# A change to a kernel

A Trainium2 kernel in Tile. Each change is traced through the code before it is run; then its result is given, and at the end why.

## The inputs

From the reference program:

~~~python
D_MODEL = 1024
BATCH = 1
SEQ = 256
DEPTH = 4
N_MIXERS = 3
SB_HEADS = 16
SB_HEAD_DIM = D_MODEL // SB_HEADS
SB_Q_BLOCK = 128
CONV_WIDTH = 3
GLA_HEADS = 4
GLA_DK = D_MODEL // 2
GLA_DV = D_MODEL
GLA_DK_HEAD = GLA_DK // GLA_HEADS
GLA_DV_HEAD = GLA_DV // GLA_HEADS
GLA_GATE_RANK = 16
GLA_GATE_NORMALIZER = 16.0
GLA_CHUNK = 64
D_FF = 4 * D_MODEL
RMS_EPS = 1e-6
kernel_name = "hybrid_sb_conv_gla_sqrelu_sandwich"
_drawn_inputs = setup_inputs
def setup_inputs(seed: int = 0) -> dict:
    key = jax.random.key(seed)
    ks = jax.random.split(key, 16)
    n_sb = (DEPTH + 2) // 3
    n_conv = (DEPTH + 1) // 3
    n_gla = DEPTH // 3
    f32 = jnp.float32
    def nrm(k, shape, scale):
        return jax.random.normal(k, shape, f32) * scale
    d_in_gla = 2 * GLA_DK + 2 * GLA_DV + GLA_GATE_RANK
    return {
        "x": nrm(ks[0], (BATCH, SEQ, D_MODEL), 1.0),
        "norm_gains": 1.0 + nrm(ks[1], (DEPTH, 4, D_MODEL), 0.02),
        "sb_w_qkv": nrm(ks[2], (n_sb, D_MODEL, 3 * D_MODEL), D_MODEL ** -0.5),
        "sb_w_o": nrm(ks[3], (n_sb, D_MODEL, D_MODEL), D_MODEL ** -0.5),
        "conv_w_in": nrm(ks[4], (n_conv, D_MODEL, 3 * D_MODEL), D_MODEL ** -0.5),
        "conv_w": nrm(ks[5], (n_conv, CONV_WIDTH, D_MODEL), CONV_WIDTH ** -0.5),
        "conv_w_out": nrm(ks[6], (n_conv, D_MODEL, D_MODEL), D_MODEL ** -0.5),
        "gla_w_in": nrm(ks[7], (n_gla, D_MODEL, d_in_gla), D_MODEL ** -0.5),
        "gla_w_gate_up": nrm(ks[8], (n_gla, GLA_GATE_RANK, GLA_DK), GLA_GATE_RANK ** -0.5),
        "gla_b_gate": nrm(ks[9], (n_gla, GLA_DK), 0.1),
        "gla_head_norm": 1.0 + nrm(ks[10], (n_gla, GLA_HEADS, GLA_DV_HEAD), 0.02),
        "gla_w_o": nrm(ks[11], (n_gla, GLA_DV, D_MODEL), GLA_DV ** -0.5),
        "ffn_w_up": nrm(ks[12], (DEPTH, D_MODEL, D_FF), D_MODEL ** -0.5),
        "ffn_w_down": nrm(ks[13], (DEPTH, D_FF, D_MODEL), D_FF ** -0.5),
    }
def setup_inputs(seed=0):
    import zlib
    import numpy as np
    out = dict(_drawn_inputs(seed))
    spreads = {}
    factors = {'gla_b_gate': 2.887, 'gla_head_norm': 6.915}
    for name, (base, spread) in spreads.items():
        noise = np.random.default_rng([zlib.crc32(name.encode()), seed]).standard_normal(out[name].shape)
        drawn = base * np.exp(spread * noise) if base else spread * noise
        out[name] = __import__('jax').numpy.asarray(drawn.astype(out[name].dtype))
    for name, factor in factors.items():
        out[name] = (out[name] * factor).astype(out[name].dtype)
    return out
~~~

## The kernel

This version passes the check below.

~~~python
from contextlib import ExitStack
import numpy as np
import concourse.bass as bass
import concourse.tile as tile
from concourse import mybir
from concourse._compat import with_exitstack
F32 = mybir.dt.float32
F32R = mybir.dt.float32r
I32 = mybir.dt.int32
AF = mybir.ActivationFunctionType
ALU = mybir.AluOpType
PSUM = bass.MemoryType.PSUM
P = 128
D = 1024
UNIT = 1024
KT = D // P
SEQ = 256
NT = SEQ // P
DFF = 4096
DEPTH = 4
EPS = 1e-6
NEG = -1.0e30
LEVELS = [64, 32, 16, 8, 4, 2, 1]
HEADS = 4
NP = 8
C_ID, C_TRI, C_MSK, C_A = 0, 128, 256, 512
C_END = C_A + 16 * 128
M_LEV, M_DIAG, M_END = 0, 7 * 64, 7 * 64 + 128
def shape_constants():
    cf = np.zeros((P, C_END), np.float32)
    i = np.arange(P)
    cf[:, C_ID:C_ID + P] = np.eye(P)
    cf[:, C_TRI:C_TRI + P] = np.where(i[:, None] >= i[None, :], -1.0, 0.0)
    cf[:, C_MSK:C_MSK + P] = np.where(i[:, None] >= i[None, :], NEG, 0.0)
    cf[:, C_MSK + P:C_MSK + 2 * P] = cf[:, C_MSK:C_MSK + P]
    ci = np.zeros((P, M_END), np.int32)
    j, t = i[:, None], i[None, :]
    for n, s in enumerate(LEVELS):
        mid = (t // (2 * s)) * (2 * s) + s
        up = (t >= mid) & (j >= mid) & (j <= t)
        low = (t < mid) & (j > t) & (j < mid)
        for c in (C_A, C_A + 8 * P):
            cf[:, c + n * P:c + (n + 1) * P] = (up | low).astype(np.float32)
        uppers = i[(i // s) % 2 == 1]
        same = (i[:, None] // (2 * s)) == (uppers[None, :] // (2 * s))
        lower = ((i // s) % 2 == 0)[:, None]
        ci[:, M_LEV + n * 64:M_LEV + (n + 1) * 64] = (same & lower).astype(np.int32)
    cf[:, C_A + 7 * P:C_A + 8 * P] = (j > t).astype(np.float32)
    cf[:, C_A + 15 * P:C_A + 16 * P] = (j <= t).astype(np.float32)
    ci[:, M_DIAG:M_DIAG + P] = np.eye(P, dtype=np.int32)
    return cf, ci
@with_exitstack
def hybrid_kernel(ctx: ExitStack, tc: tile.TileContext, x, norm_gains, sb_w_qkv, sb_w_o,
                  conv_w_in, conv_w, conv_w_out, gla_w_in, gla_w_gate_up, gla_b_gate,
                  gla_head_norm, gla_w_o, ffn_w_up, ffn_w_down, const_f, const_i, out,
                  phases=None, LA=6, RAW=5, RING=9, SLOTS=20, HP=400, AP=200, EP=200, XP=-40, TP=(400, -80),
                  F1=5.9, F2=1.3, G0=2.0, G1=2.0, LAG=1, PS=2,
                  DEC=([(0, 0), (0, 1), (0, 2), (0, 3), (1, 3), (1, 0)], [(1, 1), (1, 2)])):
    nc = tc.nc
    all_phases = []
    for l in range(DEPTH):
        all_phases += [(("sb", "conv", "gla")[l % 3], l), ("ffn", l)]
    if phases is None:
        phases = all_phases
    def pool(name, bufs, **kw):
        return ctx.enter_context(tc.tile_pool(name=name, bufs=bufs, **kw))
    cp = pool("const", 1)
    rawp = pool("raw", RAW)
    hip = pool("hi", RING)
    lop = pool("lo", RING)
    slots = pool("slots", SLOTS)
    smp = pool("sm", 16)
    accp = pool("accp", 4, space=PSUM)
    cnt = [0]
    def nm(s):
        cnt[0] += 1
        return f"{s}{cnt[0]}"
    def T(pl, shape, dt, tag):
        return pl.tile(shape, dt, tag=tag, name=nm(tag))
    def small(n=1):
        return T(smp, [P, 8], F32, "sm")[:, 0:n]
    def acc_tile():
        return T(accp, [P, 1024], F32, "acc")
    def wk_tile():
        return acc_tile()[:, 0:512]
    def slot(shape=(P, 1024), dt=F32):
        return T(slots, list(shape), dt, "s")
    def scratch():
        return slot()
    def mm(o, l, r, start, stop):
        nc.tensor.matmul(out=o, lhsT=l, rhs=r, start=start, stop=stop, skip_group_check=True)
    nc.scalar.preload_act_table_set("natural_log_exp_and_others")
    h = []
    xv = x.rearrange("b (t p) d -> (b t) p d", p=P)
    for t in range(NT):
        ht = T(cp, [P, D], F32, f"h{t}")
        h.append(ht)
    for cs in (slice(0, 512), slice(512, D)):
        nc.sync.dma_start(out=h[0][:, cs], in_=xv[0][:, cs])
    cfl = T(cp, [P, C_A], F32, "cf")
    nc.scalar.dma_start(out=cfl[:, 0:P], in_=const_f[:, 0:P])
    ident = cfl[:, C_ID:C_ID + P]
    cr = T(cp, [P, C_A], F32R, "cr")
    ident_r, tri_r, msk_r = cr[:, C_ID:C_ID + P], cr[:, C_TRI:C_TRI + P], cr[:, C_MSK:C_MSK + 2 * P]
    mones = T(cp, [P, P], F32, "mones")
    nc.vector.memset(mones, -1.0)
    ones_r = T(cp, [P, P], F32R, "onesr")
    nc.vector.tensor_copy(out=ones_r, in_=mones)
    mhalf = T(cp, [P, 8], F32, "mhalf")
    nc.vector.memset(mhalf, -0.5)
    plan = []
    index = {}
    def add(key, w, k0, n, c0, b):
        a = UNIT // b
        for j in range(n // a):
            index[(key, j)] = len(plan)
            plan.append(((key, j), rows(w, k0 + j * a, a, c0, b), b))
    def rows(w, k0, n, c0, c):
        return w[k0 * P:(k0 + n) * P, c0:c0 + c].rearrange("(a p) c -> p a c", p=P)
    XG = 2
    for kind, l in phases:
        if kind == "ffn":
            for g in range(8):
                if g < XG:
                    if g == 0:
                        for j in range(4):
                            for gg in range(XG):
                                add((l, "up", gg, j), ffn_w_up[l], 2 * j, 2, 512 * gg, 512)
                else:
                    for k in range(2):
                        add((l, "up", g, k), ffn_w_up[l], 0, 8, 512 * g + 256 * k, 256)
                if g >= 2:
                    add((l, "dn", g - 2), ffn_w_down[l], 4 * (g - 2), 4, 0, 1024)
            for g in (6, 7):
                add((l, "dn", g), ffn_w_down[l], 4 * g, 4, 0, 1024)
        elif kind == "sb":
            w = sb_w_qkv[l // 3]
            add((l, "v"), w, 0, 8, 2048, 1024)
            for g in range(4):
                add((l, "q", g), w, 0, 8, 256 * g, 256)
                add((l, "k", g), w, 0, 8, 1024 + 256 * g, 256)
            add((l, "o"), sb_w_o[l // 3], 0, 8, 0, 1024)
        elif kind == "conv":
            w = conv_w_in[0]
            add((l, "b"), w, 0, 8, 0, 1024)
            for g in range(4):
                add((l, "c", g), w, 0, 8, 1024 + 256 * g, 256)
                add((l, "u", g), w, 0, 8, 2048 + 256 * g, 256)
            add((l, "o"), conv_w_out[0], 0, 8, 0, 1024)
        else:
            w = gla_w_in[0]
            add((l, "v"), w, 0, 8, 1024, 1024)
            for i in range(2):
                for g in range(2):
                    add((l, "qk"[i], g), w, 0, 8, 512 * i + 256 * g, 256)
            add((l, "g"), w, 0, 8, 2048, 1024)
            add((l, "o"), gla_w_o[0], 0, 8, 0, 1024)
    ready = {}
    emitted = [0]
    def emit_upto(n):
        while emitted[0] < min(n, len(plan)):
            key, view, b = plan[emitted[0]]
            raw = T(rawp, [P, UNIT], F32, "raw")
            nc.sync.dma_start(out=raw.rearrange("p (a b) -> p a b", b=b), in_=view)
            hi = T(hip, [P, UNIT], F32R, "hi")
            lo = T(lop, [P, UNIT], F32R, "lo")
            for j in range(PS):
                cs = slice(j * UNIT // PS, (j + 1) * UNIT // PS)
                nc.scalar.copy(out=hi[:, cs], in_=raw[:, cs])
                nc.vector.tensor_tensor(out=lo[:, cs], in0=raw[:, cs], in1=hi[:, cs].bitcast(F32), op=ALU.subtract)
            ready[key] = (hi.rearrange("p (a b) -> p a b", b=b), lo.rearrange("p (a b) -> p a b", b=b))
            emitted[0] += 1
    def need(key, j=0):
        emit_upto(index[(key, j)] + 1 + LA)
        return ready[(key, j)]
    gains = {}
    def gain(l, i, eng=None):
        if (l, i) not in gains:
            gt = slot()
            (eng or nc.sync).dma_start(out=gt, in_=norm_gains[l:l + 1, i, :].broadcast_to([P, D]))
            gains[(l, i)] = gt
        return gains[(l, i)]
    def split(hi, lo, src):
        nc.scalar.copy(out=hi, in_=src)
        nc.vector.tensor_tensor(out=lo, in0=src, in1=hi.bitcast(F32), op=ALU.subtract)
    def rstd_of(ss, n=1, more=None):
        r = small(n)
        v = small(n)
        if more is None:
            nc.gpsimd.tensor_scalar(out=v, in0=ss, scalar1=EPS, scalar2=None, op0=ALU.add)
        else:
            nc.gpsimd.tensor_scalar(out=v, in0=ss, scalar1=more, scalar2=EPS, op0=ALU.add, op1=ALU.add)
        nc.gpsimd.tensor_tensor(out=r, in0=v, in1=mhalf[:, 0:n], op=ALU.pow)
        return r
    def sumsq(src):
        ss = small()
        nc.scalar.activation(out=scratch()[:, 0:src.shape[1]], in_=src, func=AF.Square, scale=1.0 / 32.0, accum_out=ss)
        return ss
    def add_norm(accs, l, i, t, dst=None):
        g = gain(l, i)
        ag = scratch()
        ss = []
        c = 0
        for a in accs:
            cs = slice(c, c + a.shape[1])
            c += a.shape[1]
            ss.append(sumsq(a))
            nc.vector.tensor_tensor(out=ag[:, cs], in0=a, in1=g[:, cs], op=ALU.mult)
        r = rstd_of(ss[0], 1, *ss[1:])
        for n, cs in enumerate([slice(0, D)] if dst is None else [slice(0, 512), slice(512, D)]):
            nc.vector.scalar_tensor_tensor(out=h[t][:, cs], in0=ag[:, cs], scalar=r, in1=h[t][:, cs], op0=ALU.mult, op1=ALU.add)
            if dst is not None:
                (nc.sync, nc.scalar)[n].dma_start(out=dst[:, cs], in_=h[t][:, cs])
    xt = T(cp, [P, KT, 2, SEQ], F32R, "xt")
    xth, xtl = xt[:, :, 0, :], xt[:, :, 1, :]
    def transposes(src, dst, n):
        for j in range(n):
            nc.tensor.transpose(out=dst[:, j * P:(j + 1) * P], in_=src[:, j * P:(j + 1) * P], identity=ident)
    def pre_norm(l, i, t, first=False):
        g = gain(l, i)
        xn = scratch()
        if first:
            r = rstd_of(sumsq(h[t][:, 0:512]), 1, sumsq(h[t][:, 512:D]))
        else:
            ss = sumsq(h[t])
            nc.vector.tensor_tensor(out=xn, in0=h[t], in1=g, op=ALU.mult)
            r = rstd_of(ss)
        for half in range(2):
            cs = slice(half * 512, (half + 1) * 512)
            xh = xn[:, cs]
            if first:
                nc.vector.scalar_tensor_tensor(out=xh, in0=h[t][:, cs], scalar=r, in1=g[:, cs], op0=ALU.mult, op1=ALU.mult)
            else:
                nc.vector.tensor_scalar(out=xh, in0=xh, scalar1=r, scalar2=None, op0=ALU.mult)
        return xn
    def turned(xn, t):
        w = acc_tile()
        transposes(xn, w, 8)
        return banks(w)
    def spread(ws, t):
        for half, w in enumerate(ws):
            wv = w.rearrange("p (a b) -> p a b", b=P)
            sl = (slice(None), slice(4 * half, 4 * half + 4), slice(t * P, (t + 1) * P))
            split(xth[sl], xtl[sl], wv)
    def banks(acc):
        return [acc[:, 0:512], acc[:, 512:1024]]
    def x_stat(acc, lh, ll, units, first, last):
        for _ in x_stat_steps(acc, lh, ll, units, first, last):
            pass
    def x_stat_steps(acc, lh, ll, units, first, last):
        nk = len(units)
        for k, ws in enumerate(units):
            st, sp = first and k == 0, last and k == nk - 1
            for n, (wh, wl) in enumerate(ws):
                mm(acc[n], lh[k], wh, st, False)
            for n, (wh, wl) in enumerate(ws):
                mm(acc[n], lh[k], wl, False, False)
            for n, (wh, wl) in enumerate(ws):
                mm(acc[n], ll[k], wh, False, sp)
            yield 0.65 * len(ws)
    def xs(t):
        ts = slice(t * P, (t + 1) * P)
        return [xth[:, k, ts] for k in range(KT)], [xtl[:, k, ts] for k in range(KT)]
    def wide(key, j):
        hi, lo = need(key, j)
        return [(hi[:, 0, n * 512:(n + 1) * 512], lo[:, 0, n * 512:(n + 1) * 512]) for n in range(2)]
    def x_proj_steps(acc, t, key):
        lh, ll = xs(t)
        for j in range(KT):
            yield from x_stat_steps(banks(acc), lh[j:], ll[j:], [wide(key, j)], j == 0, j == KT - 1)
    def x_proj(t, key):
        acc = acc_tile()
        for _ in x_proj_steps(acc, t, key):
            pass
        return acc
    def w_stat_steps(o, key):
        for k in range(KT):
            hi, lo = need(key, k // 4)
            for j in range(2):
                cs = slice(j * P, (j + 1) * P)
                bank = o[:, j * 512:(j + 1) * 512]
                mm(bank, hi[:, k % 4, cs], xt[:, k, :, :].rearrange("p c s -> p (c s)"), k == 0, False)
                mm(bank[:, SEQ:2 * SEQ], lo[:, k % 4, cs], xth[:, k, :], False, k == KT - 1)
            yield 0.69
    def w_stat(o, key):
        for _ in w_stat_steps(o, key):
            pass
    def parts_of(o):
        v = o.rearrange("p (j c s) -> p j c s", j=2, c=2)
        return v[:, :, 0, :], v[:, :, 1, :]
    def pair(ap):
        return ap.rearrange("p (a b) -> p a b", b=SEQ)
    def w_sum(o, out, small_out, scale=None):
        lead, small_ = parts_of(o)
        if scale is None:
            nc.scalar.copy(out=pair(small_out), in_=small_)
            nc.vector.tensor_tensor(out=pair(out), in0=lead, in1=pair(small_out), op=ALU.add)
        else:
            nc.scalar.activation(out=pair(small_out), in_=small_, func=AF.Copy, scale=scale)
            nc.vector.scalar_tensor_tensor(out=pair(out), in0=lead, scalar=scale, in1=pair(small_out),
                                           op0=ALU.mult, op1=ALU.add)
    class Fill:
        def __init__(self, *gens):
            self.gens = list(gens)
        def __call__(self, us=None):
            while self.gens and (us is None or us > 0.15):
                try:
                    us_ = next(self.gens[0])
                    if us is not None:
                        us -= us_
                except StopIteration:
                    self.gens.pop(0)
    def u_pair():
        return slot((P, 4, SEQ), F32R), slot((P, 4, SEQ), F32R)
    def out_proj_steps(l, us, finish):
        for t in range(NT):
            acc = acc_tile()
            ts = slice(t * P, (t + 1) * P)
            for j in range(KT):
                yield from x_stat_steps(banks(acc), [us[j // 4][0][:, j % 4, ts]], [us[j // 4][1][:, j % 4, ts]],
                                        [wide((l, "o"), j)], j == 0, j == KT - 1)
            finish([acc], t)
    def out_proj(l, us, finish):
        Fill(out_proj_steps(l, us, finish))()
    def ffn(l, finish, final=False):
        us = {}
        accs = [None, None]
        parts = {}
        def up_x():
            prs = [u_pair() for _ in range(XG)]
            for g in range(XG):
                us[g] = prs[g]
            for t in range(NT):
                acc = acc_tile()
                lh, ll = xs(t)
                for k in range(4):
                    un = [need((l, "up", g, k)) for g in range(XG)]
                    ws = [[(hi[:, a, :], lo[:, a, :]) for hi, lo in un] for a in range(2)]
                    x_stat(banks(acc), lh[2 * k:], ll[2 * k:], ws, k == 0, k == 3)
                r = scratch()
                nc.scalar.activation(out=r, in_=acc, func=AF.Relu)
                s = scratch()
                nc.vector.tensor_tensor(out=s, in0=r, in1=r, op=ALU.mult)
                w = acc_tile()
                transposes(s, w, 8)
                for g in range(XG):
                    sl = (slice(None), slice(0, 4), slice(t * P, (t + 1) * P))
                    split(us[g][0][sl], us[g][1][sl], banks(w)[g].rearrange("p (a b) -> p a b", b=P))
        def up_w(g):
            us[g] = u_pair()
            for k in range(2):
                w = acc_tile()
                w_stat(w, (l, "up", g, k))
                ys = scratch()
                y, s = ys[:, 0:512], ys[:, 512:1024]
                w_sum(w, y, s)
                nc.vector.scalar_tensor_tensor(out=s, in0=y, scalar=0.0, in1=y, op0=ALU.max, op1=ALU.mult)
                split(us[g][0][:, 2 * k:2 * k + 2, :].rearrange("p a b -> p (a b)"),
                      us[g][1][:, 2 * k:2 * k + 2, :].rearrange("p a b -> p (a b)"), s)
        def down(g, ts_):
            for k in range(4):
                for t in ts_:
                    if accs[t] is None:
                        accs[t] = acc_tile()
                        parts[t] = banks(accs[t])
                        if final and t == NT - 1:
                            parts[t][1] = acc_tile()[:, 0:512]
                    sl = slice(t * P, (t + 1) * P)
                    x_stat(parts[t], [us[g][0][:, k, sl]], [us[g][1][:, k, sl]], [wide((l, "dn", g), k)],
                           g == 0 and k == 0, g == 7 and k == 3)
        up_x()
        for g in range(XG, 8):
            up_w(g)
            if g >= 2:
                down(g - 2, (0, 1))
        for t in range(NT):
            if final and t == NT - 1:
                for n in range(2):
                    for g in (6, 7):
                        for k in range(4):
                            sl = slice(t * P, (t + 1) * P)
                            x_stat(parts[t][n:], [us[g][0][:, k, sl]], [us[g][1][:, k, sl]],
                                   [wide((l, "dn", g), k)[n:n + 1]], False, g == 7 and k == 3)
            else:
                down(6, (t,))
                down(7, (t,))
            finish(parts[t] if final and t == NT - 1 else [accs[t]], t)
    def sb(l, finish):
        qpad = []
        for i in range(4):
            q = slot((P, 2, 2, SEQ), F32R)
            nc.gpsimd.memset(q.bitcast(F32), 0.0)
            qpad.append(q)
        vs = []
        if l == 0:
            accs = [acc_tile() for _ in range(NT)]
            gens = [x_proj_steps(accs[t], t, (l, "v")) for t in range(NT)]
            for j in range(KT + LAG):
                for t in range(NT):
                    if 0 <= j - LAG * t < KT:
                        next(gens[t])
        for t in range(NT):
            acc = accs[t] if l == 0 else x_proj(t, (l, "v"))
            v = slot()
            if t == 0:
                nc.vector.tensor_copy(out=v, in_=acc)
            else:
                nc.scalar.copy(out=v, in_=acc)
            vs.append(v)
        us = [u_pair(), u_pair()]
        def qk_steps(g, res):
            w = acc_tile()
            yield from w_stat_steps(w, (l, "q", g))
            qs = []
            ys = scratch()
            wv = pair(ys[:, 0:512])
            with tc.high_priority(offset=EP):
                w_sum(w, ys[:, 0:512], ys[:, 512:1024])
                for j in range(2):
                    q = qpad[(2 * g + j) % 4]
                    for hd in range(2):
                        rs = slice(64 * hd, 64 * hd + 64)
                        nc.scalar.activation(out=q[rs, 0, hd, :], in_=wv[rs, j, :], func=AF.Copy, scale=0.125)
                        nc.vector.scalar_tensor_tensor(out=q[rs, 1, hd, :], in0=wv[rs, j, :], scalar=0.125,
                                                       in1=q[rs, 0, hd, :].bitcast(F32), op0=ALU.mult, op1=ALU.subtract)
                    qs.append(q)
            w = acc_tile()
            yield from w_stat_steps(w, (l, "k", g))
            k = slot((P, 2, 512), F32R)
            ys = scratch()
            with tc.high_priority(offset=EP):
                w_sum(w, ys[:, 0:512], ys[:, 512:1024])
                split(k[:, 0, :], k[:, 1, :], ys[:, 0:512])
            res[g] = (qs, k)
        def logits(pairs):
            res = []
            for q, k in pairs:
                z = acc_tile()
                z0, z1 = z[:, 0:512], z[:, 512:768]
                z0v = z0.rearrange("p (a b) -> p a b", b=SEQ)
                mm(z0v[:, :, 0:P], ident_r, msk_r.rearrange("p (a b) -> p a b", b=P), True, False)
                mm(z1, ident_r, msk_r, True, False)
                for a, b in ((0, 0), (0, 1), (1, 0)):
                    mm(z0, k[:, a, 0:P], q[:, b, :, :].rearrange("p a b -> p (a b)"), False, False)
                for a, b in ((0, 0), (0, 1), (1, 0)):
                    mm(z1, k[:, a, P:2 * P], q[:, b, :, P:2 * P], False, False)
                res.append((z, scratch()[:, 0:768], scratch()[:, 0:768], slot((P, 768), F32R), slot((P, 768), F32R)))
            for z, a, sp, sh, sl in res:
                nc.scalar.activation(out=a, in_=z[:, 0:768], func=AF.Abs)
            for z, a, sp, sh, sl in res:
                nc.scalar.activation(out=a, in_=a, func=AF.Exp, scale=-1.0)
            for z, a, sp, sh, sl in res:
                nc.scalar.activation(out=a, in_=a, func=AF.Ln, bias=1.0)
                nc.vector.scalar_tensor_tensor(out=sp, in0=z[:, 0:768], scalar=0.0, in1=a, op0=ALU.max, op1=ALU.add)
            for z, a, sp, sh, sl in res:
                nc.scalar.copy(out=sh, in_=sp)
                nc.vector.tensor_tensor(out=sl, in0=sp, in1=sh.bitcast(F32), op=ALU.subtract)
            return [(z, sh, sl) for z, a, sp, sh, sl in res]
        def suffix(zs):
            wts = []
            for z, sh, sl in zs:
                z0, z1 = z[:, 0:512], z[:, 512:768]
                z0v = z0.rearrange("p (a b) -> p a b", b=SEQ)
                for n, s in enumerate((sh, sl)):
                    s1 = s[:, 512:768]
                    mm(z1, tri_r, s1, False, n == 1)
                    mm(z0, tri_r, s[:, 0:512], False, False)
                    mm(z0v[:, :, P:2 * P], ones_r, s1.rearrange("p (a b) -> p a b", b=P), False, n == 1)
                wt = scratch()[:, 0:768]
                nc.scalar.activation(out=wt, in_=z[:, 0:768], func=AF.Exp)
                wts.append((z, wt))
            return wts
        def mixed(pr, zw):
            z, wt = zw
            o = z[:, 768:1024]
            for hd in range(2):
                rows_ = slice(64 * hd, 64 * hd + 64)
                vc = slice(pr * P + 64 * hd, pr * P + 64 * hd + 64)
                mm(o[rows_, 0:SEQ], vs[0][:, vc], wt[:, hd * SEQ:(hd + 1) * SEQ], True, False)
                mm(o[rows_, P:SEQ], vs[1][:, vc], wt[:, 512 + hd * P:512 + (hd + 1) * P], False, True)
            split(us[pr // 4][0][:, pr % 4, :], us[pr // 4][1][:, pr % 4, :], o)
        rest_of_constants()
        qkv = {}
        Fill(qk_steps(0, qkv))()
        proj = out_proj_steps(l, us, finish)
        for g in range(4):
            qs, k = qkv[g]
            fill = Fill(qk_steps(g + 1, qkv)) if g < 3 else Fill(proj)
            with tc.high_priority(offset=AP):
                zs = logits([(qs[0], k[:, :, 0:SEQ]), (qs[1], k[:, :, SEQ:512])])
            fill(F1)
            with tc.high_priority(offset=XP):
                ws = suffix(zs)
            fill(F2)
            with tc.high_priority(offset=AP):
                mixed(2 * g, ws[0])
            fill(None if g < 3 else 0)
            with tc.high_priority(offset=AP):
                mixed(2 * g + 1, ws[1])
        fill()
    def conv(l, finish):
        cw = T(cp, [P, 3, KT], F32, "cw")
        nc.gpsimd.dma_start(out=cw, in_=conv_w[0].rearrange("i (k p) -> p i k", p=P))
        bt = [slot((P, 4, SEQ)) for _ in range(2)]
        bs = []
        for t in range(NT):
            acc = x_proj(t, (l, "b"))
            b = scratch()
            nc.scalar.copy(out=b, in_=acc)
            bs.append(b)
        def turn(t):
            for half in range(2):
                w = wk_tile()
                transposes(bs[t][:, half * 512:], w, 4)
                nc.vector.tensor_copy(out=bt[half][:, :, t * P:(t + 1) * P], in_=w.rearrange("p (a b) -> p a b", b=P))
        turn(0)
        us = [u_pair(), u_pair()]
        for g in range(4):
            w = acc_tile()
            w_stat(w, (l, "c", g))
            cs = scratch()
            c, y = cs[:, 0:512], cs[:, 512:1024]
            w_sum(w, c, y)
            if g == 0:
                turn(1)
            w = acc_tile()
            w_stat(w, (l, "u", g))
            us_ = scratch()
            w_sum(w, us_[:, 0:512], us_[:, 512:1024])
            hp = slot((P, 2, SEQ + 2))
            nc.gpsimd.memset(hp[:, :, 0:2], 0.0)
            nc.vector.tensor_tensor(out=hp[:, :, 2:SEQ + 2], in0=pair(us_[:, 0:512]), in1=pair(c), op=ALU.mult)
            for j in range(2):
                f = 2 * g + j
                yj = y[:, j * SEQ:(j + 1) * SEQ]
                nc.scalar.activation(out=yj, in_=hp[:, j, 0:SEQ], func=AF.Copy, scale=cw[:, 0, f:f + 1])
                for i in (1, 2):
                    nc.vector.scalar_tensor_tensor(out=yj, in0=hp[:, j, i:i + SEQ], scalar=cw[:, i, f:f + 1],
                                                   in1=yj, op0=ALU.mult, op1=ALU.add)
            btv = bt[g // 2][:, 2 * (g % 2):2 * (g % 2) + 2, :].rearrange("p a b -> p (a b)")
            yb = scratch()[:, 0:512]
            nc.vector.tensor_tensor(out=yb, in0=y, in1=btv, op=ALU.mult)
            sl = (slice(None), slice(2 * (g % 2), 2 * (g % 2) + 2), slice(None))
            split(us[g // 2][0][sl].rearrange("p a b -> p (a b)"), us[g // 2][1][sl].rearrange("p a b -> p (a b)"), yb)
        out_proj(l, us, finish)
    def gla(l, finish):
        dma = nc.sync.dma_start
        wg = slot((P, 512))
        nc.gpsimd.memset(wg, 0.0)
        dma(out=wg[0:16, :], in_=gla_w_gate_up[0])
        dma(out=wg[32:33, :], in_=gla_b_gate)
        alr = slot((P, KT, 16))
        dma(out=alr, in_=rows(gla_w_in[0], 0, 8, 3072, 16))
        alw = [slot((P, KT, P), F32R) for _ in range(2)]
        for a in alw:
            nc.gpsimd.memset(a.bitcast(F32), 0.0)
        split(alw[0][:, :, 0:16], alw[1][:, :, 0:16], alr)
        amats = []
        for t in range(NT):
            st = slot((P, 8 * P))
            dma(out=st, in_=const_f[:, C_A + 8 * P * t:C_A + 8 * P * (t + 1)])
            am = slot((P, 8 * P), F32R)
            nc.vector.tensor_copy(out=am, in_=st)
            amats.append(am.rearrange("p (a b) -> p a b", b=P))
        vs = []
        for t in range(NT):
            acc = x_proj(t, (l, "v"))
            v = slot()
            nc.scalar.copy(out=v, in_=acc)
            vs.append(v)
        w = wk_tile()
        for k in range(KT):
            mm(w[:, 0:SEQ], alw[0][:, k, :], xth[:, k, :], k == 0, False)
            mm(w[:, 0:SEQ], alw[0][:, k, :], xtl[:, k, :], False, False)
            mm(w[:, 0:SEQ], alw[1][:, k, :], xth[:, k, :], False, k == KT - 1)
        alT = slot((P, SEQ))
        with tc.high_priority(offset=AP):
            nc.scalar.copy(out=alT, in_=w[:, 0:SEQ])
            nc.gpsimd.memset(alT[32:33, :], 1.0)
        qk4 = [slot((P, HEADS, SEQ)) for _ in range(2)]
        def qk_unit(i, g):
            w = acc_tile()
            yield from w_stat_steps(w, (l, ("q", "k")[i], g))
            o = qk4[i][:, 2 * g:2 * g + 2, :].rearrange("p a b -> p (a b)")
            w_sum(w, o, scratch()[:, 0:512], float(P) ** -0.5 if i == 0 else None)
        Fill(qk_unit(0, 0))()
        ghl = [slot((P, NT, 512), F32R) for _ in range(2)]
        with tc.high_priority(offset=AP):
            w = acc_tile()
            for t in range(NT):
                mm(w[:, t * 512:(t + 1) * 512], alT[:, t * P:(t + 1) * P], wg, True, True)
            a, lg = scratch(), scratch()
            nc.scalar.activation(out=a, in_=w, func=AF.Abs)
            nc.scalar.activation(out=a, in_=a, func=AF.Exp, scale=-1.0)
            nc.scalar.activation(out=a, in_=a, func=AF.Ln, bias=1.0)
            nc.vector.scalar_tensor_tensor(out=lg, in0=w, scalar=0.0, in1=a, op0=ALU.min, op1=ALU.subtract)
            split(*(g.rearrange("p a b -> p (a b)") for g in ghl), lg)
        es = {}
        def decays(t, pr):
            acc = acc_tile()
            av = acc.rearrange("p (h l b) -> p h l b", h=HEADS, l=2)
            for hd in range(HEADS):
                for n in range(2):
                    mm(av[:, hd, :, :], ghl[n][:, t, hd * P:(hd + 1) * P], amats[t][:, 2 * pr:2 * pr + 2, :], n == 0, n == 1)
            e = slot()
            nc.scalar.activation(out=e, in_=acc, func=AF.Exp, scale=1.0 / 16.0)
            es[(t, pr)] = e.rearrange("p (h l b) -> p h l b", h=HEADS, l=2)
        fill = Fill(qk_unit(0, 1), qk_unit(1, 0), qk_unit(1, 1))
        fill(5.2)
        for t, pr in DEC[0]:
            decays(t, pr)
            fill(1.4)
        fill()
        cif = slot((P, M_END), I32)
        dma(out=cif, in_=const_i)
        hn = slot()
        dma(out=hn, in_=gla_head_norm.rearrange("a h d -> a (h d)").broadcast_to([P, D]))
        q4, k4 = qk4
        def diagonal(t):
            ts = slice(t * P, (t + 1) * P)
            pt = slot((P, HEADS, P))
            nc.gpsimd.memset(pt, 0.0)
            w = wk_tile()
            for hd in range(HEADS):
                mm(w[:, hd * P:(hd + 1) * P], k4[:, hd, ts], q4[:, hd, ts], True, True)
            dm = cif[:, M_DIAG:M_DIAG + P].rearrange("p (a b) -> p a b", a=1).broadcast_to([P, HEADS, P])
            nc.vector.copy_predicated(out=pt, mask=dm, data=w.rearrange("p (a b) -> p a b", b=P))
            return pt
        def weigh(t, pr):
            ts = slice(t * P, (t + 1) * P)
            ev = es[(t, pr)]
            for lv in range(2):
                n = 2 * pr + lv
                e = ev[:, :, lv, :]
                if n == 7:
                    nc.vector.tensor_tensor(out=e, in0=e, in1=(k4, q4)[t][:, :, ts], op=ALU.mult)
                else:
                    s = LEVELS[n]
                    for half, src in ((0, k4), (1, q4)):
                        def vw(ap):
                            return ap.rearrange("p h (b x s) -> p h b x s", x=2, s=s)[:, :, :, half, :]
                        nc.vector.tensor_tensor(out=vw(e), in0=vw(e), in1=vw(src[:, :, ts]), op=ALU.mult)
        def level_scores(t, pr, pt):
            ev = es[(t, pr)]
            sw = wk_tile()
            for lv in range(2):
                n = 2 * pr + lv
                if n == 7:
                    continue
                s = LEVELS[n]
                so = sw[:, lv * 256:(lv + 1) * 256].rearrange("p (h c) -> p h c", h=HEADS)
                for hd in range(HEADS):
                    mu = ev[:, hd, lv, :].rearrange("p (b x s) -> p b x s", x=2, s=s)[:, :, 1, :]
                    mm(so[:, hd, :], ev[:, hd, lv, :], mu, True, True)
                po = pt.rearrange("p h (b x s) -> p h b x s", x=2, s=s)[:, :, :, 1, :]
                ms = cif[:, M_LEV + 64 * n:M_LEV + 64 * (n + 1)].rearrange("p (a b s) -> p a b s", a=1, s=s)
                ms = ms.broadcast_to([P, HEADS, 64 // s, s])
                nc.vector.copy_predicated(out=po, mask=ms, data=so.rearrange("p h (b s) -> p h b s", s=s))
        def gate_steps(t, res):
            acc = acc_tile()
            yield from x_proj_steps(acc, t, (l, "g"))
            a = scratch()
            nc.scalar.activation(out=a, in_=acc, func=AF.Abs)
            nc.scalar.activation(out=a, in_=a, func=AF.Exp, scale=-1.0)
            nc.scalar.activation(out=a, in_=a, func=AF.Ln, bias=1.0)
            nc.vector.scalar_tensor_tensor(out=a, in0=acc, scalar=0.0, in1=a, op0=ALU.min, op1=ALU.subtract)
            nc.scalar.activation(out=a, in_=a, func=AF.Exp)
            gg = slot()
            nc.vector.tensor_tensor(out=gg, in0=acc, in1=a, op=ALU.mult)
            nc.gpsimd.tensor_tensor(out=gg, in0=gg, in1=hn, op=ALU.mult)
            res[t] = gg
        def mix(t, parts, gg, us):
            acc = acc_tile()
            for hd in range(HEADS):
                o = acc[:, hd * 256:(hd + 1) * 256]
                for n, (pt, v) in enumerate(parts):
                    mm(o, pt[:, hd, :], v[:, hd * 256:(hd + 1) * 256], n == 0, n == len(parts) - 1)
            ss = small(HEADS)
            jk = scratch()
            for hd in range(HEADS):
                cs = slice(hd * 256, (hd + 1) * 256)
                nc.scalar.activation(out=jk[:, cs], in_=acc[:, cs], func=AF.Square, scale=1.0 / 16.0, accum_out=ss[:, hd:hd + 1])
            og = scratch()
            nc.vector.tensor_tensor(out=og, in0=acc, in1=gg, op=ALU.mult)
            r = rstd_of(ss, HEADS)
            for half in range(2):
                for hd in (2 * half, 2 * half + 1):
                    cs = slice(hd * 256, (hd + 1) * 256)
                    nc.vector.tensor_scalar(out=og[:, cs], in0=og[:, cs], scalar1=r[:, hd:hd + 1], scalar2=None, op0=ALU.mult)
                w = wk_tile()
                transposes(og[:, half * 512:], w, 4)
                sl = (slice(None), slice(0, 4), slice(t * P, (t + 1) * P))
                split(us[half][0][sl], us[half][1][sl], w.rearrange("p (a b) -> p a b", b=P))
        gates = {}
        fill = Fill(gate_steps(0, gates))
        for pr in range(4):
            weigh(0, pr)
        p0 = diagonal(0)
        fill(G0)
        for pr in range(4):
            with tc.high_priority(offset=AP):
                level_scores(0, pr, p0)
            fill(G0)
            if pr < len(DEC[1]):
                decays(*DEC[1][pr])
        fill()
        fill = Fill(gate_steps(1, gates))
        for pr in (3, 0, 1, 2):
            weigh(1, pr)
        us = [u_pair(), u_pair()]
        p1 = diagonal(1)
        fill(G1)
        with tc.high_priority(offset=AP):
            mix(0, [(p0, vs[0])], gates[0], us)
        w = wk_tile()
        for hd in range(HEADS):
            mm(w[:, hd * P:(hd + 1) * P], es[(0, 3)][:, hd, 1, :], es[(1, 3)][:, hd, 1, :], True, True)
        px = slot((P, HEADS, P))
        nc.scalar.copy(out=px.rearrange("p a b -> p (a b)"), in_=w)
        for pr in (3, 0, 1, 2):
            with tc.high_priority(offset=AP):
                level_scores(1, pr, p1)
            fill(G1)
        fill()
        with tc.high_priority(offset=AP):
            mix(1, [(px, vs[0]), (p1, vs[1])], gates[1], us)
        out_proj(l, us, finish)
    pre = {"ffn": 2}
    k, l = phases[0]
    gain(l, pre.get(k, 0), nc.sync)
    with tc.manual_schedule(engines={mybir.EngineType.DVE, mybir.EngineType.Activation}):
        first = (l, pre.get(k, 0))
        ws = turned(pre_norm(*first, 0, True), 0)
        emit_upto(1)
        spread(ws, 0)
        nc.sync.dma_start(out=h[1], in_=xv[1])
        ws = turned(pre_norm(*first, 1), 1)
        emit_upto(2)
        spread(ws, 1)
        emit_upto(3)
        emit_upto(LA)
    rest = [True]
    def rest_of_constants():
        if rest:
            rest.pop()
            nc.gpsimd.dma_start(out=cfl[:, P:C_A], in_=const_f[:, P:C_A])
            nc.vector.tensor_copy(out=cr, in_=cfl)
    outv = out.rearrange("b (t p) d -> (b t) p d", p=P)
    for n, (kind, l) in enumerate(phases):
        nxt = phases[n + 1] if n + 1 < len(phases) else None
        def finish(acc, t, kind=kind, l=l, nxt=nxt):
            with tc.high_priority(offset=HP):
                add_norm(acc, l, 3 if kind == "ffn" else 1, t, None if nxt else outv[t])
                if nxt:
                    xn = pre_norm(nxt[1], pre.get(nxt[0], 0), t)
            if nxt:
                with tc.high_priority(offset=TP[t]):
                    ws = turned(xn, t)
                with tc.high_priority(offset=HP):
                    spread(ws, t)
        if kind == "ffn":
            ffn(l, finish, nxt is None)
        else:
            {"sb": sb, "conv": conv, "gla": gla}[kind](l, finish)
_INS = ["x", "norm_gains", "sb_w_qkv", "sb_w_o", "conv_w_in", "conv_w", "conv_w_out", "gla_w_in",
        "gla_w_gate_up", "gla_b_gate", "gla_head_norm", "gla_w_o", "ffn_w_up", "ffn_w_down"]
_OUTS = [((1, 256, 1024), "float32")]
def kernel(**inputs):
    import concourse.bacc as _bacc
    from concourse.bass_utils import run_bass_kernel_spmd as _run
    nc = _bacc.Bacc("TRN2", target_bir_lowering=False, num_devices=1)
    inputs = dict(inputs)
    inputs["const_f"], inputs["const_i"] = shape_constants()
    arrays, args = {}, []
    for name in _INS + ["const_f", "const_i"]:
        a = np.ascontiguousarray(inputs[name])
        arrays[f"in_{name}_dram"] = a
        args.append(nc.dram_tensor(f"in_{name}_dram", a.shape, mybir.dt.from_np(a.dtype), kind="ExternalInput").ap())
    for i, (shape, dtype) in enumerate(_OUTS):
        dt = mybir.dt.from_np(np.dtype(dtype))
        args.append(nc.dram_tensor(f"out_{i}_dram", shape, dt, kind="ExternalOutput").ap())
    with tile.TileContext(nc) as tc:
        hybrid_kernel(tc, *args)
    r = _run(nc, [arrays], core_ids=[0])
    got = tuple(r.results[0][f"out_{i}_dram"] for i in range(len(_OUTS)))
    return got[0]
~~~

## The check

Each version is built for the chip and then run in the instruction-level simulator with its race detector on. The run must end, and the outputs must be finite and agree with the reference within bounds. A version can fail by a data race, a semaphore race, a deadlock, NaN or inf, wrong values, a read of memory that it has not written, or a refusal by the build. The simulator fills memory that was never written with NaN and refuses most reads of bytes that still belong to an earlier tile. Tile gives a tile its slot at its first write; tiles of one tag take their slots in the order in which the code first writes them, while other ready work may be reordered; a deadlock over slots is found when the kernel is built.

## Change 1, to the kernel above

~~~diff
--- before.py
+++ after.py
@@ -70,7 +70,8 @@
     lop = pool("lo", RING)
     slots = pool("slots", SLOTS)
     smp = pool("sm", 16)
-    accp = pool("accp", 4, space=PSUM)
+    accp = pool("accp", 2, space=PSUM)
+    unitp = pool("unitp", 2, space=PSUM)
     cnt = [0]
     def nm(s):
         cnt[0] += 1
@@ -82,7 +83,9 @@
     def acc_tile():
         return T(accp, [P, 1024], F32, "acc")
     def wk_tile():
-        return acc_tile()[:, 0:512]
+        return unit_tile()[:, 0:512]
+    def unit_tile():
+        return T(unitp, [P, 1024], F32, "unit")
     def slot(shape=(P, 1024), dt=F32):
         return T(slots, list(shape), dt, "s")
     def scratch():
@@ -234,7 +237,7 @@
                 nc.vector.tensor_scalar(out=xh, in0=xh, scalar1=r, scalar2=None, op0=ALU.mult)
         return xn
     def turned(xn, t):
-        w = acc_tile()
+        w = unit_tile()
         transposes(xn, w, 8)
         return banks(w)
     def spread(ws, t):
@@ -312,9 +315,9 @@
                     self.gens.pop(0)
     def u_pair():
         return slot((P, 4, SEQ), F32R), slot((P, 4, SEQ), F32R)
-    def out_proj_steps(l, us, finish):
+    def out_proj_steps(l, us, finish, first=acc_tile):
         for t in range(NT):
-            acc = acc_tile()
+            acc = first() if t == 0 else acc_tile()
             ts = slice(t * P, (t + 1) * P)
             for j in range(KT):
                 yield from x_stat_steps(banks(acc), [us[j // 4][0][:, j % 4, ts]], [us[j // 4][1][:, j % 4, ts]],
@@ -341,7 +344,7 @@
                 nc.scalar.activation(out=r, in_=acc, func=AF.Relu)
                 s = scratch()
                 nc.vector.tensor_tensor(out=s, in0=r, in1=r, op=ALU.mult)
-                w = acc_tile()
+                w = unit_tile()
                 transposes(s, w, 8)
                 for g in range(XG):
                     sl = (slice(None), slice(0, 4), slice(t * P, (t + 1) * P))
@@ -349,7 +352,7 @@
         def up_w(g):
             us[g] = u_pair()
             for k in range(2):
-                w = acc_tile()
+                w = unit_tile()
                 w_stat(w, (l, "up", g, k))
                 ys = scratch()
                 y, s = ys[:, 0:512], ys[:, 512:1024]
@@ -409,7 +412,7 @@
             vs.append(v)
         us = [u_pair(), u_pair()]
         def qk_steps(g, res):
-            w = acc_tile()
+            w = unit_tile()
             yield from w_stat_steps(w, (l, "q", g))
             qs = []
             ys = scratch()
@@ -424,7 +427,7 @@
                         nc.vector.scalar_tensor_tensor(out=q[rs, 1, hd, :], in0=wv[rs, j, :], scalar=0.125,
                                                        in1=q[rs, 0, hd, :].bitcast(F32), op0=ALU.mult, op1=ALU.subtract)
                     qs.append(q)
-            w = acc_tile()
+            w = unit_tile()
             yield from w_stat_steps(w, (l, "k", g))
             k = slot((P, 2, 512), F32R)
             ys = scratch()
@@ -482,7 +485,7 @@
         rest_of_constants()
         qkv = {}
         Fill(qk_steps(0, qkv))()
-        proj = out_proj_steps(l, us, finish)
+        proj = out_proj_steps(l, us, finish, unit_tile)
         for g in range(4):
             qs, k = qkv[g]
             fill = Fill(qk_steps(g + 1, qkv)) if g < 3 else Fill(proj)
@@ -516,14 +519,14 @@
         turn(0)
         us = [u_pair(), u_pair()]
         for g in range(4):
-            w = acc_tile()
+            w = unit_tile()
             w_stat(w, (l, "c", g))
             cs = scratch()
             c, y = cs[:, 0:512], cs[:, 512:1024]
             w_sum(w, c, y)
             if g == 0:
                 turn(1)
-            w = acc_tile()
+            w = unit_tile()
             w_stat(w, (l, "u", g))
             us_ = scratch()
             w_sum(w, us_[:, 0:512], us_[:, 512:1024])
@@ -579,7 +582,7 @@
             nc.gpsimd.memset(alT[32:33, :], 1.0)
         qk4 = [slot((P, HEADS, SEQ)) for _ in range(2)]
         def qk_unit(i, g):
-            w = acc_tile()
+            w = unit_tile()
             yield from w_stat_steps(w, (l, ("q", "k")[i], g))
             o = qk4[i][:, 2 * g:2 * g + 2, :].rearrange("p a b -> p (a b)")
             w_sum(w, o, scratch()[:, 0:512], float(P) ** -0.5 if i == 0 else None)
~~~

### Trace

1. The diff, hunk by hunk.
 - Pools: `accp` goes from 4 buffers to 2, and a new PSUM pool `unitp` has 2.
 - `wk_tile` now slices a `unit_tile()`, and `unit_tile` allocates [128, 1024] fp32 under tag "unit".
 - `turned`: its transposed tile moves to "unit".
 - `out_proj_steps`: the t = 0 tile comes from `first()`, default `acc_tile`; t = 1 stays "acc".
 - `up_x`: the transpose target moves to "unit"; the projection stays "acc".
 - `up_w`: the `w_stat` target moves to "unit".
 - `qk_steps`: both targets move to "unit".
 - `sb`: `proj` passes `unit_tile`.
 - `conv`: the two `w_stat` targets move to "unit".
 - `qk_unit` in gla: moves to "unit".
 - Everything else that calls `acc_tile()` keeps tag "acc", now with 2 slots: x_proj, the `accs` of sb at l = 0, logits, the gla logs, decays, gates, mix, and `down` in the ffn.

2. Space and names. One tile is 1024 × 4 = 4096 bytes, which is two 2 KiB banks. Two pools × 2 × 4096 = 16384 bytes, exactly the 16 KiB per partition that the Trainium skill (PSUM page) gives, and the same total as 4 × 4096 before. `unit_tile` is defined after `wk_tile`, but is only looked up at call time. The default `first=acc_tile` is bound when `out_proj_steps` is defined, after `acc_tile` exists. Each 512-column half remains one bank, so every matmul still targets one bank.

3. Preamble. `turned(..., 0)` and `turned(..., 1)` use one unit tile each, and both are released by `spread`. Two slots are enough.

4. sb, l = 0. `accs = [acc_tile() for _ in range(NT)]` makes two "acc" tiles, both open during the staggered loop. They are copied to `v` and released. `qk_steps` takes one unit tile for q and one for k. Then `logits` takes two "acc" tiles z, held until `mixed(2g)` and `mixed(2g+1)`. Does a third "acc" get a first write in between? For g = 0..2 the fill is `qk_steps`, unit only. The next g's first z needs only `mixed(2g)` of this g, which does not depend on it.

5. sb, g = 3. The fill is `proj`. Each step yields 0.65 × 2 = 1.3. `fill(5.9)` runs j = 0..4 and `fill(1.3)` runs j = 5, all on t = 0, which is now a unit tile. Reads of `us` rows 0..5 come after mixed(0)..mixed(5). The final `fill()` runs j = 6, 7 after mixed(7), then `finish([acc], 0)`, whose `turned` takes the second unit slot. Only then does t = 1 take an "acc" slot, with both z tiles past their last emitted reader. The count holds at 2 and 2.

6. conv. `x_proj` takes one "acc" at a time. In the g loop the c tile, the two `turn(1)` tiles and the u tile are all "unit"; each is read by copies or `w_sum` emitted before the next one, so the slots rotate. Output projection with the default `first`: t = 0 acc, its `turned` in unit, then t = 1 acc. Nothing is held across.

7. gla. While `gate_steps(0)` is part way, one "acc" is open; `level_scores` uses `wk_tile` (unit), and `decays(*DEC[1][pr])` uses one more "acc", read at once by the Exp. That makes two. In the second half, `gate_steps(1)` is open and `mix(0, ...)` takes one; its transposes go to unit. `mix(1)` comes after `fill()`. `qk_unit` is unit beside `decays` in acc. The peak is two "acc" and one "unit".

8. ffn, non-final (l = 0, 1, 2). `up_x` opens one "acc" per t, released by the Relu. `down(0, (0, 1))` then opens accs[0] and accs[1], held to `finish`. `up_w` beside them uses only units. Two "acc" tiles are open and no third is wanted before finish(t = 0).

9. ffn, final (l = 3, `nxt is None`). In `down`, at g = 0, k = 0:
 - t = 0: `accs[0] = acc_tile()`, written by x_stat; first "acc" slot.
 - t = 1: `accs[1] = acc_tile()`, then `if final and t == NT - 1: parts[t][1] = acc_tile()[:, 0:512]`. That is a third "acc" tile. x_stat runs `mm(acc[n], lh[k], wh, ...)`: n = 0 writes accs[1], second slot; n = 1 writes the third tile.
 The up_x tiles do not count here: their readers are all earlier.
 Formerly 3 tiles here plus one for up_w made 4. Now the tag has 2.

10. Can either slot come free before that write? accs[0]'s last readers are in `add_norm` of `finish([accs[0]], 0)`, after `down(6, (0,))` and `down(7, (0,))`. accs[1] is read in the finish for t = 1, which also reads parts[1][1], so it cannot be released without the third tile.

11. Could the scheduler rescue this by pulling all t = 0 matmuls forward and finishing t = 0 first? That needs all 8 × 4 = 32 "dn" weight tiles at t = 0. With b = 1024, `a = UNIT // b` = 1, so each (g, k) is one hi and one lo tile from rings of RING = 9. The tile for (g = 0, k = 0) is also read by the matmul into parts[1][1], which is blocked, so it is never released; the same is true of k = 1, 2, 3 and of every later dn tile. The interleaved up weights can pass only until the ninth held dn tile fills the ring. g = 7 is never reached, so accs[0] is never completed or released. The cycle is: third tile → accs[0] release → dn g = 7 weights → hi slot → matmul into third tile. Priority cannot break it, since first writes of a tag follow code order.

12. Does something else fail before it? The build orders all instructions before any simulation, so data faults would come later. The moved tiles keep their writers, start flags and readers: `w_stat` still starts both banks at k == 0 over 512 columns, and `transposes` covers all 1024 columns. No engine or operand kind changed.

13. Weighing. Space, names and the phases up to the last ffn close. The last ffn needs three "acc" tiles open together with two slots, and the only other way out is shut by the 9-slot weight ring. It holds on every schedule, so the forecast is a slot deadlock found while the kernel is built.

Verdict before the run: it deadlocks (chance of passing: 3 in 100).

### Result

The version deadlocked.

~~~text
DeadlockException: Deadlock detected!
Tile acc1673_9610 (needed by I-9612, InstMatmult from kernel.py::94) is waiting for a slot of tag 'acc' of pool 'accp' (bufs=2); all of that tag's slots are held by acc1668_9594, acc1672_9609.
Tile hi1711_9851 (needed by I-9853, InstTensorCopy from kernel.py::172) is waiting for a slot of tag 'hi' of pool 'hi' (bufs=9); all of that tag's slots are held by hi1638_9373, hi1641_9381, hi1654_9487, hi1657_9511, hi1678_9639, hi1681_9659, hi1687_9682, hi1690_9706, hi1708_9831.
Tile raw1731_9981 (needed by I-9982, InstDMACopy from kernel.py::167) is waiting for a slot of tag 'raw' of pool 'raw' (bufs=5); all of that tag's slots are held by raw1710_9849, raw1716_9872, raw1719_9896, raw1724_9927, raw1727_9951.
If the tiles on a line above must be live at the same time, raise bufs= for their tag or give some of them another tag.
  line 785, in kernel: with tile.TileContext(nc) as tc:
~~~

## Trying a fix

Steps 9 to 11 found this: acc1673 is the third tile, acc1668 and acc1672 are accs[0] and accs[1], and nine held hi tiles block the ring. The repair must give parts[1][1] a slot outside 'acc'; 'unit' has one to spare beside up_w.

~~~diff
--- before.py
+++ after.py
@@ -368,5 +368,5 @@
                         parts[t] = banks(accs[t])
                         if final and t == NT - 1:
-                            parts[t][1] = acc_tile()[:, 0:512]
+                            parts[t][1] = wk_tile()
                     sl = slice(t * P, (t + 1) * P)
                     x_stat(parts[t], [us[g][0][:, k, sl]], [us[g][1][:, k, sl]], [wide((l, "dn", g), k)],
~~~

The last ffn then holds two "acc" tiles and one "unit" tile to its end. One unit slot remains for up_w(3) to up_w(7), whose tiles are each released by w_sum; the last finish calls no turned. This matches the former three plus one, with PSUM still 16384 bytes. The new risk is up_w waiting on that single slot while weights fill the ring, but w_sum needs no later weight. The message names no earlier phase. Chance of passing: 94 in 100.

The patched version passed the check.

The pass confirms that two `acc` slots hold both `down` accumulators and that `up_w` works beside the held `unit` tile; the patched version was not run on a chip. The patch cures the fault and keeps the split of pools. It gives up the overlap of two `unit` tiles while `up_w(3)` to `up_w(7)` run. Another place to mend is the `if final` line, since `banks(accs[t])` already supplies the second half, so the repair did not have to go outside `acc`. `accs[0]` is held only until the finish at t = 0 has read it, not to the end of the phase.

## Why change 1 failed

Tiles of one tag that must live together need at least that many bufs, and a tile that waits for a slot gets it only if the work that releases one does not depend on the waiting tile; the message's closing advice states the first half. In the kernel before the change, the single `acc` tag had four slots, which covered the three tiles held together in the last `ffn` and one rotating for `up_w`.

On a chip. The build stops while the instructions are being ordered, so no program exists and nothing reaches a chip.

The trace in hindsight. Steps 9 and 11 decided it: the count of open `acc` tiles against two slots, and the weight ring that shuts the way out. Step 10 gives a false reason for `accs[1]`: `add_norm` reads its two parts in separate instructions, so the readers of `accs[1]` do not need the third tile's data. What keeps `accs[1]` held is the ring of step 11, since its n = 0 matmuls also need all 32 `dn` tiles. The verdict is unaffected.

The recounts agree: 2 × 2 × 4096 = 16384 bytes of PSUM, five trips from `fill(5.9)` and one from `fill(1.3)`, and 32 `dn` tiles against RING = 9. The patched version, which keeps the same split of pools, settles that sb, conv, gla and the non-final ffn pass this check with two slots per tag. The trace named no second fault.

To carry over. When a tag's bufs are lowered, as by a split of the tag, count the tiles held together in every phase, conditional allocations such as one under `final` included. Then check whether a blocked tile also pins slots of another tag, such as a weight ring, that the releasing work needs.
